# A change to a kernel

A Trainium2 kernel in raw Bass. Each change is traced through the code before it is run; then its result is given, and at the end why.

## The inputs

From the reference program:

~~~python
D_MODEL = 1024
BATCH = 1
SEQ = 512
DEPTH = 2
DEC_BATCH = 8
DEC_SEQ = 8
PAST_LEN = 4096
PAGE_SIZE = 128
N_MIXERS = 2
N_LAYERS_A = (DEPTH + 1) // 2
N_LAYERS_B = DEPTH // 2
PLE_DIM = 256
CONV_W = 4
D_RNN = 1536
N_BLOCKS_A = 6
BLOCK_A = D_RNN // N_BLOCKS_A
LRU_C = 8.0
INNER_M = 2 * D_MODEL
N_HEADS_M = 4
HEAD_DIM_M = INNER_M // N_HEADS_M
QKV_BLOCK = 4
N_QKV_BLOCKS = INNER_M // QKV_BLOCK
CHUNK_M = 64
D_FF = ((8 * D_MODEL + 3 * 256 - 1) // (3 * 256)) * 256
EPS = 1e-6
kernel_name = "hybrid_rglru_mlstm_decoder_step"
~~~

The reference program's inputs, by name, type and shape:

~~~text
x_prompt: float32 [1, 512, 1024]
x_sample: float32 [8, 8, 1024]
state_rglru_conv: float32 [1, 8, 3, 1536]
state_rglru_h: float32 [1, 8, 1536]
state_mlstm_conv: float32 [1, 8, 3, 2048]
state_mlstm_C: float32 [1, 8, 4, 512, 512]
state_mlstm_n: float32 [1, 8, 4, 512]
state_mlstm_m: float32 [1, 8, 4]
p_prompt: float32 [2, 1, 512, 256]
p_sample: float32 [2, 8, 8, 256]
norm_mix: float32 [2, 1024]
norm_ffn: float32 [2, 1024]
norm_final: float32 [1024]
rg_w_in: float32 [1, 1024, 3072]
rg_conv_w: float32 [1, 4, 1536]
rg_conv_b: float32 [1, 1536]
rg_w_r: float32 [1, 6, 256, 256]
rg_b_r: float32 [1, 1536]
rg_w_i: float32 [1, 6, 256, 256]
rg_b_i: float32 [1, 1536]
rg_lambda: float32 [1, 1536]
rg_w_out: float32 [1, 1536, 1024]
ml_w_in: float32 [1, 1024, 4096]
ml_conv_w: float32 [1, 4, 2048]
ml_conv_b: float32 [1, 2048]
ml_w_q: float32 [1, 512, 4, 4]
ml_w_k: float32 [1, 512, 4, 4]
ml_w_v: float32 [1, 512, 4, 4]
ml_w_gates: float32 [1, 6144, 8]
ml_b_gates: float32 [1, 8]
ml_norm: float32 [1, 2048]
ml_w_out: float32 [1, 2048, 1024]
ffn_w_up: float32 [2, 1024, 5632]
ffn_w_down: float32 [2, 2816, 1024]
ple_w_proj: float32 [2, 256, 1024]
ple_w_gate: float32 [2, 1024, 1024]
ple_b_gate: float32 [2, 1024]
~~~

## The kernel

This version passes the check below. Parts that the changes do not touch are left out, as marked.

~~~python
import itertools
from contextlib import ExitStack, contextmanager
import concourse.bass as bass
from concourse import mybir
F32 = mybir.dt.float32
F32R = mybir.dt.float32r
ALU = mybir.AluOpType
ACT = mybir.ActivationFunctionType
ds = bass.ds
P = 128
D_MODEL, SEQ, DEC_B, DEC_S = 1024, 512, 8, 8
N_STOK = DEC_B * DEC_S
GROUP_T = N_STOK // 2
T = SEQ + N_STOK
HALF_T = T // 2
HALF_TP = SEQ - HALF_T
D_RNN, INNER, D_FF, PLE = 1536, 2048, 2816, 256
CONV_W, TAIL = 4, 3
HEADS, HD = 4, 512
CX, CR, CI, CF = D_MODEL // P, D_RNN // P, INNER // P, D_FF // P
GROUPS = [(0, 8), (8, 8), (16, 6)]
EPS = 1e-6
SEG = TAIL + DEC_S
XB0 = TAIL + SEQ
WPAD = XB0 + DEC_B * SEG
WCONV = WPAD - TAIL
HSEG = 1 + DEC_S
WSCAN = SEQ + DEC_B * HSEG
NEG = -1.0e30
TOTAL = 484
RING = 4
FIRST = 1
UNITS = 8
CSLOTS = 6
HALVES = 2 * UNITS * HEADS
FORMS = {"11": (0, 0, 0), "12": (0, 1, 0), "22": (0, 1, 1), "s3": (0, 0, 1), "s1": (1, 0, 0), "s2": (1, 1, 0), "s4": (1, 2, 0)}
PRODUCTS = [("11", "x11"), ("12", "x21"), ("s2", "t2"), ("s3", "t3"), ("s1", "t1"), ("s4", "x22"), ("22", "t4")]
T_FORMS = ("t1", "t2", "t3", "t4")
UP_JOBS = [(g, j) for g, (_, gn) in enumerate(GROUPS) for j in range(gn // 2)]
FFN_SLABS = sum(8 * (gn // 2) + 4 * (gn // 2) for _, gn in GROUPS)
FFN_FIRST = (84, 84 + FFN_SLABS + 20 + 96)
GROUP_FIRST = [sum(12 * (gn // 2) for _, gn in GROUPS[:g]) for g in range(len(GROUPS))]
def seven(g, j):
    return g > 0 or j > 1
SEVEN_JOBS = [gj for gj in UP_JOBS if seven(*gj)]
def seven_first(layer, g, j):
    return FFN_FIRST[layer] + GROUP_FIRST[g] + 8 * j
SUM_SLABS = {seven_first(layer, g, j) + k + 1 for layer in range(2) for g, j in SEVEN_JOBS for k in range(4)}
LAYER_SUM_SLABS = 4 * len(SEVEN_JOBS)
SEVEN_STARTS = [(2, 0, 1, 3, 6, 4, 5, 7), (7, 0, 1, 6, 5, 2, 3, 4), (0, 4, 5, 6, 7, 1, 2, 3)]
FIRST_ORDER = [(0, 1, 2, 3, 4, 5, 6), (0, 1, 2, 3, 4, 5, 6), (0, 3, 4, 5, 1, 2, 6)]
DOWN_BANKS = [((0, 1, 6, 7), (2, 3, 4, 5)), ((0, 1, 6, 7), (2, 3, 4, 5))]
def seven_number(layer, g, j):
    return layer * len(SEVEN_JOBS) + SEVEN_JOBS.index((g, j))
def seven_banks(g, j):
    a, b, c, d, e, f, k, x = SEVEN_STARTS[g]
    for _ in range(j - (2 if g == 0 else 0)):
        a, b, c, d, e, f, k, x = d, f, k, e, x, b, c, a
    return (a, b, c, d, e, f, k), (tuple(sorted((x, a))), (b, c))
HI_SLOTS, LO_SLOTS, RAW_SLOTS = (0, 1), (2, 3), (4, 5)
STATES_STORED = [16 * (1 + len(range(slot, HALVES, CSLOTS))) for slot in range(CSLOTS)]
UNIT_BANKS = (4, 5, 6, 7)
VECS_LOADED = 16 * 7
ROWS_LOADED = 16 * 8
STATE_JOBS = 2
RG_N = 6
RG_SLABS = 10 * RG_N
DVE_SLABS = 4 * (RG_N - 1)
OUT_SLABS = (11, 1, 6, 6)
OUT_AHEAD = (5, 1, 6, 6)
def rg_slabs(s):
    return 0 if s == 0 else 10 * s - 2
def xb_use(s):
    return 2 * s if s else 1
def g_use(s):
    return 2 * s + 1
def r_use(b):
    return 2 * b + 2
# ... lines 79 to 86 stand in the diff
        return [("v0", (4,)), ("v1", (5,)), ("v2", (6,)), ("v3", (7,)), ("v4", (0,)), ("qt", UNIT_BANKS), ("gates", (2, 3)),
                ("qs", (1,)), ("gate_rows", (2, 3)), ("kt", UNIT_BANKS), ("ks", (0,)), ("vs", (4, 5)), ("sc0", (2,)), ("st", (6, 7)), ("sc13", (3,)),
                ("cols", (0,)), ("sel0", (1,)), ("sel2", (0,)), ("sc2s", (1,)), ("u0", UNIT_BANKS),
                ("r0", (2,)), ("r1", (3,)), ("r2", (1,)), ("r3", (2,)), ("pv0", (3,)), ("u1", UNIT_BANKS), ("pv1", (1,))] \
            + [(name, {"ds": (2,), "pv2": (3,), "pv3": (1,), "den": (3,), "cp0": (1,), "hp": (3,), "cp1": (2,), "cp2": (2,), "cn": (1,),
# ... lines 92 to 98 stand in the diff
DONE = {(h, name): i + 1 for i, (h, name, _) in enumerate(PIECES)}
DIAG_USED = [max(DONE[h, name] for name in ("v4", "qt", "qs", "kt", "ks", "vs")) for h in range(HEADS)]
def at(h, name):
    return BANKS[h, name][0]
FREED = {(h, name, b): sum(b in banks for _, _, banks in PIECES[:i + 1])
         for i, (h, name, own) in enumerate(PIECES) for b in own}
PROBS_AT = [0, 512, 896, 1152, 1280]
TOKEN_TILES = [(i * P, min(P, T - i * P)) for i in range(-(-T // P))]
class Tally:
    looped = None
    def __init__(self, step=1):
        self.step, self.at, self.k, self.j, self.per = step, 0, 0, None, 0
    def adv(self, n=1):
        if self.j is None:
            assert Tally.looped is None, "a tally that the loop doesn't know"
            self.at += n
        else:
            self.k += n
        return self.now()
    def now(self):
        if self.j is None or not self.per:
            return (self.at + self.k) * self.step
        return self.j * (self.per * self.step) + (self.at + self.k) * self.step
def is_zero(count):
    return isinstance(count, int) and count == 0
@contextmanager
def loop(eng, n, per):
    with eng.Fori(0, n) as j:
        Tally.looped = per
        for t, p in per.items():
            t.j, t.per, t.k = j, p, 0
        yield j
        for t, p in per.items():
            assert t.k == p, (t.k, p)
            t.j, t.k, t.at = None, 0, t.at + p * n
        Tally.looped = None
def hybrid_trunk(nc, I, O):
    ctx = ExitStack()
    with ctx:
        def sb_in(stack, name, shape, dt=F32):
            return stack.enter_context(nc.sbuf_tensor(name, shape, dt))
        def sb(name, shape, dt=F32):
            return sb_in(ctx, name, shape, dt)
        credits = {}
        def sem(name, credit=0):
            s = ctx.enter_context(nc.semaphore(name))
            credits[id(s)] = credit
            return s
        waits_passed = {}
        def give_credit(eng, *sems):
            for s in sems:
                eng.nop().then_inc(s, credits[id(s)])
        def stand_alone(eng):
            if Tally.looped is not None:
                eng.sem_inc(waits_passed[id(eng)])
        X = sb("X", [P, CX, T])
        RSTD = sb("RSTD", [P, T])
        SQUARE_SUM = sb("SQUARE_SUM", [P, 2, T])
        SQUARES = sb("SQUARES", [P, 2, T])
        IDENT = sb("IDENT", [P, P])
        ONES = sb("ONES", [P, P])
        VECS1 = sb("VECS1", [P, P])
        VECS2 = sb("VECS2", [P, P])
        LAM8 = sb("LAM8", [P, 3, CR])
        EPS_COL = sb("EPS_COL", [P, 1])
        RSTD_COLS = sb("RSTD_COLS", [P, 8])
        RG_STATE_IN = sb("RG_STATE_IN", [P, CR + 2, 32])
        RG_STATE_OUT = sb("RG_STATE_OUT", [P, CR, 36])
        ML_CONV_IN = sb("ML_CONV_IN", [P, CI, 24])
        ML_CONV_OUT = sb("ML_CONV_OUT", [P, CI, 27])
# ... lines 169 to 227 left out
        with ExitStack() as p0:
# ... lines 229 to 232 left out
            XC_HI, XC_LO = sb_in(p0, "XC_HI", [P, 2, T], F32R), sb_in(p0, "XC_LO", [P, 2, T], F32R)
# ... lines 234 to 314 left out
        ps = ctx.enter_context(nc.psum_tensor("ps", [P, 8, 512], F32))
# ... lines 316 to 327 left out
        act_step, dve_step, pool_step = sem("act_step"), sem("dve_step"), sem("pool_step")
# ... lines 329 to 356 left out
        piece_done = sem("piece_done")
# ... lines 358 to 400 left out
        def _(sp):
# ... lines 402 to 496 left out
            def ple(layer):
                for m in range(4):
                    slab(w_slab(I["ple_w_proj"][layer], 0, slice(m * 256, m * 256 + 256)))
                with loop(sp, 2, {lo_t: 8}) as j:
                    for m in range(2):
                        for k in range(4):
                            slab(w_slab(I["ple_w_gate"][layer], k, ds(j * 512 + m * 256, 256)))
# ... lines 504 to 518 left out
            with loop(sp, 4, {lo_t: 8}) as j:
                for m in range(2):
                    for k in range(4):
                        slab(w_slab(ml_in, k, ds(j * 512 + m * 256, 256)))
# ... lines 523 to 544 left out
            def spread_rows(h):
                for name in ("den", "ds"):
                    bank = at(h - 1, name)
                    sp.wait_ge(bank_freed[bank], FREED[h - 1, name, bank])
                sp.wait_ge(piece_done, DONE[h - 1, "ds"])
# ... lines 550 to 579 left out
            for g in range(2):
# ... lines 581 to 583 left out
                with loop(sp, 2, {lo_t: 8}) as j:
                    for m in range(2):
                        for k in range(4):
                            slab(w_slab(ml_out, 4 * g + k, ds(j * 512 + m * 256, 256)))
# ... lines 588 to 617 left out
        def _(pool):
# ... lines 619 to 662 left out
            def rg_pads(c0):
                pool.tensor_copy(
                    XB_PAD[:, :, XB0:XB0 + DEC_B * SEG].rearrange("p m (b t) -> p m b t", b=DEC_B)[:, :, :, 0:TAIL],
                    RG_STATE_IN[:, ds(c0, 2), 0:24].rearrange("p m (b t) -> p m b t", b=DEC_B)).then_inc(pads_ready, 1)
# ... lines 667 to 717 left out
            def g_lo(j, dst_h, dst_l, src):
                pool.tensor_tensor(dst_l[:, ds(j * 2, 2), :], src[:, :, :], dst_h[:, ds(j * 2, 2), :].bitcast(F32),
# ... lines 720 to 837 left out
            def values_lo(h):
                pool.wait_ge(v_high, h + 1)
                if not h:
                    pool.wait_ge(piece_done, DONE[h, "pv3"])
# ... lines 842 to 863 left out
            def small_lo(j, dst_h, dst_l):
                pool.wait_ge(y_hi, ys.adv())
                pool.tensor_tensor(dst_l[:, ds(j, 2), :], GATED[:, :, :], dst_h[:, ds(j, 2), :].bitcast(F32),
# ... lines 867 to 887 left out
        def _(act):
# ... lines 889 to 917 left out
            def prep(c0, gain, hi, norm=True):
                act.wait_ge(x_ready, xr.adv())
                stand_alone(act)
                for m in range(2):
                    if gain is None:
                        ins = act.activation(hi[:, ds(c0 + m, 1), :], X[:, ds(c0 + m, 1), :], ACT.Copy)
                    else:
                        ins = act.activation(hi[:, ds(c0 + m, 1), :], X[:, ds(c0 + m, 1), :], ACT.Copy,
                                             scale=VECS1[:, ds(gain + c0 + m, 1)])
                ins.then_inc(xn_hi, 1)
                if norm:
# ... lines 929 to 932 left out
                    act.activation(SQUARES[:, :, :], X[:, ds(c0, 2), :], ACT.Square).then_inc(sq_ready, 1)
# ... lines 934 to 1143 left out
            def gate(s, c, bias):
                return act.activation(GATE[:, c].rearrange("p (h n) -> p h n", h=2), psv[:, s, c, :, 0:HALF_T], ACT.Sigmoid,
                                      bias=VECS2[:, ds(bias, 1)])
# ... lines 1147 to 1299 left out
            def sample_values(h, g):
                act.wait_ge(piece_done, DONE[h, f"n{g}"])
                act.activation(NUM_ROWS[:, g, :], ps[:, 0, :], ACT.Copy).then_inc(bank_freed[0], 1)
            def squares(h):
                act.wait_ge(bank_freed[at(h, "pv3")], FREED[h, "pv3", at(h, "pv3")])
# ... lines 1305 to 1315 left out
            def square_denominators(h):
                for name in ("den", "ds"):
# ... lines 1318 to 1320 left out
            def prompt_normaliser(h):
                bank = at(h, "cn")
                act.wait_ge(piece_done, DONE[h, "cn"])
# ... lines 1324 to 1332 left out
                act.wait_ge(bank_freed[bank], FREED[h, "nt", bank])
                act.activation(N_Q[:, :, :], XC[:, 4 * h:4 * h + 4, SEQ:T], ACT.Square).then_inc(squares_s, 1)
            def gains(m):
                for c in range(2 * m, 2 * m + 2):
                    ins = act.activation(A_HI[:, c, :], X[:, c, :], ACT.Copy, scale=VECS1[:, G_MIX + 8 + c:G_MIX + 9 + c])
                ins.then_inc(xn_hi, 1)
            query(0, 0)
            query(0, 1)
            act.wait_ge(piece_done, DONE[0, "gates"])
            for hf in range(2):
                act.activation(SUMS[:, hf * HALF_T:hf * HALF_T + HALF_T], ps[:, 2 + hf, 0:HALF_T], ACT.Copy).then_inc(bank_freed[2 + hf], 1)
            link(act.activation(ABS_F[:, 0:P], IDENT[0:HEADS, :], ACT.Exp))
            act.wait_ge(f_ready, 1)
            link(act.activation(ABS_F[:, :], F_ROW[:, :], ACT.Abs))
            link(act.activation(ABS_F[:, :], ABS_F[:, :], ACT.Exp, scale=-1.0))
            act.activation(ABS_F[:, :], ABS_F[:, :], ACT.Ln, bias=1.0).then_inc(ln_ready, 1)
            sample_columns(0, "ks", K_T)
            sample_columns(0, "qs", Q_T)
            bank = at(0, "ks")
            act.wait_ge(bank_freed[bank], FREED[0, "ks", bank])
            for g in range(2):
                t0 = SEQ + g * GROUP_T
                for c in range(4):
                    ins = act.activation(
                        K_TOKENS[:, g, c, :].rearrange("p (j r t) -> p j r t", j=4, r=4),
                        K_T[:, c, t0:t0 + GROUP_T].rearrange("p (j t) -> p j t", j=4).unsqueeze(2).broadcast_to([P, 4, 4, DEC_S]), ACT.Copy)
            ins.then_inc(k_stack_in, 1)
            values_hi(0)
            act.activation(ONES_R[:, :], ONES[:, :], ACT.Copy).then_inc(ones_ready, 1)
            act.wait_ge(t1_ready, 1)
            act.activation(EXP_ROW[:, :], M_ROW[:, :], ACT.Exp, scale=-1.0)
            act.activation(OLD_W_ROW[:, :], OLD_W_ROW[:, :], ACT.Exp)
            link(act.activation(KEY_W_ROW[:, :], KEY_W_ROW[:, :], ACT.Exp))
            for g in range(2):
                ins = act.activation(
                    KEY_W_STACK[:, g, :].rearrange("p (j r t) -> p j r t", j=4, r=4)[:, :, 0:3, :],
                    KEY_W_ROW[:, SEQ + g * GROUP_T:SEQ + g * GROUP_T + GROUP_T].rearrange("p (j t) -> p j t", j=4)
                    .unsqueeze(2).broadcast_to([HEADS, 4, 3, DEC_S]), ACT.Copy)
            ins.then_inc(rows_ready, 1)
            key_stack(0)
            for h in range(HEADS):
                if h == 0:
                    bank = at(0, "sel2")
                    act.wait_ge(piece_done, DONE[0, "sel2"])
                    act.activation(SAMPLE_ROWS[:, :, :], ps[:, bank, 0:3 * N_STOK].rearrange("p (k t) -> p k t", k=3), ACT.Copy)\
                        .then_inc(bank_freed[bank], 1)
                    value_stack(0)
                    exps_(0)
                else:
                    for c in range(4):
                        query(h, c)
                    value(h, 0)
                    value(h, 1)
                    value_stack(h)
                    value(h, 2)
                    key_stack(h)
                    value(h, 3)
                    value(h, 4)
                    values_hi(h)
                    root_mean(h - 1, "hn", SEQ, N_STOK)
                    if h == HEADS - 1:
                        gains(0)
                        gains(1)
                    probs_hi(h)
                weighted_keys(h)
                if h == HEADS - 1:
                    gains(2)
                if h == 0:
                    act.wait_ge(rows_stored, 48)
# ... lines 1402 to 1408 stand in the diff
                square_denominators(h)
                prompt_state(h, 0)
                prompt_state(h, 1)
                root_mean(h, "hp", 0, SEQ)
                prompt_normaliser(h)
                if h + 1 < HEADS:
                    sample_columns(h + 1, "qs", Q_T)
                    sample_columns(h + 1, "ks", K_T)
                prompt_state(h, 2)
                sample_values(h, 1)
                if h == HEADS - 1:
                    for slot in HI_SLOTS:
                        act.wait_ge(c_stored[slot], STATES_STORED[slot])
                    for k in range(4):
                        split_hi()
                sample_end(h)
            for g in range(2):
                if g:
                    misc.adv(STATE_JOBS)
                    uses[0].adv()
                    uses[1].adv()
                with loop(act, 2, {**split_per(8), jobs: 8, uses[0]: 1, uses[1]: 1, blk: 2}) as j:
                    for m in range(2):
                        for k in range(4):
                            split_hi()
                        jobs.adv(4)
                        b = blk.adv()
                        act.wait_ge(psum_freed[m], uses[m].adv())
                        stand_alone(act)
                        act.activation(GATE[:, :, :], GATE[:, :, :], ACT.Sigmoid).then_inc(silu_done, 1)
                        act.wait_ge(y_ready, b)
                        stand_alone(act)
                        act.activation(B_HI[:, ds(4 * j + 2 * m, 2), :], GATED[:, :, :], ACT.Copy).then_inc(y_hi, 1)
                if g:
                    act.wait_ge(acc_clear, 4)
                else:
                    root_mean(HEADS - 1, "hn", SEQ, N_STOK)
                with loop(act, 2, {**split_per(8), jobs: 8, uses[0]: 1, uses[1]: 1,
                                   **({xr: 2, sq_t: 2} if g else {})}) as j:
                    for m in range(2):
                        for k in range(4):
                            split_hi()
                        jobs.adv(4)
                        uses[m].adv()
                        if g:
                            prep(4 * j + 2 * m, G_FFN + 8, A_HI)
            ffn(1, G_FFN + 8, A_HI, G_HI)
            last_ple(P_PROJ)
        @block.vector
        def _(dve):
            step, misc, jobs, hi_t, blk = Tally(), Tally(), Tally(), Tally(), Tally()
            uses = [Tally(), Tally()]
            ys = Tally()
            def link(ins):
                ins.then_inc(dve_step, 1)
                dve.wait_ge(dve_step, step.adv())
            def xn_lo(c0, gain, hi, lo):
                dve.wait_ge(xn_hi, hi_t.adv())
                if gain is None:
                    dve.tensor_tensor(lo[:, ds(c0, 2), :], X[:, ds(c0, 2), :], hi[:, ds(c0, 2), :].bitcast(F32),
                                      ALU.subtract).then_inc(xn_ready, 1)
                    return
                for m in range(2):
                    ins = dve.scalar_tensor_tensor(
                        lo[:, ds(c0 + m, 1), :], X[:, ds(c0 + m, 1), :], VECS1[:, ds(gain + c0 + m, 1)],
                        hi[:, ds(c0 + m, 1), :].bitcast(F32), ALU.mult, ALU.subtract)
                ins.then_inc(xn_ready, 1)
            def evac_padded(dst, s):
                R = RSTD[:, :]
# ... lines 1478 to 1486 left out
            def conv(src, dst, c0, V, cw, cb, per):
                for k in range(CONV_W):
                    for m in range(2):
                        o = dst[:, m, 0:WCONV]
                        wk = V[:, ds(cw + k * per + c0 + m, 1)]
                        if k == 0:
                            ins = dve.tensor_scalar(o, src[:, m, 0:WCONV], wk, V[:, ds(cb + c0 + m, 1)], ALU.mult, ALU.add)
# ... lines 1494 to 1567 left out
            def rg_xc_lo(s):
                dve.wait_ge(xc_hi, s + 1 + FIRST)
                xp, xs = xc_seg(s)
                hp, hs = tight(XC_HI)
                lp, ls = tight(XC_LO)
                dve.tensor_tensor(lp, xp, hp.bitcast(F32), ALU.subtract)
# ... lines 1574 to 1675 left out
            def add_to_x(n_slabs, s, c0, ready):
                dve.wait_ge(slab_used, jobs.adv(n_slabs) + 2 * RING)
                xx = pair4(X[:, ds(c0, 2), :])
# ... lines 1679 to 1743 left out
            def ahead(layer, g, j, part):
                if part == 0:
# ... lines 1746 to 1817 left out
            def ple(P_PROJ, gain, hi, lo):
# ... lines 1819 to 1822 left out
                with loop(dve, 2, {jobs: 8, uses[0]: 1, uses[1]: 1, hi_t: 2, step: 2, sq_sum: 2}) as j:
                    for m in range(2):
# ... lines 1825 to 1828 left out
                        link(dve.tensor_tensor(GATE[:, :, :], GATE[:, :, :], P_PROJ[:, ds(c0, 2), :], ALU.mult))
                        dve.tensor_tensor(X[:, ds(c0, 2), :], X[:, ds(c0, 2), :], GATE[:, :, :], ALU.add).then_inc(x_ready, 1)
# ... lines 1831 to 2031 left out
            def sample_denominators(h):
                bank = at(h, "ds")
                dve.wait_ge(piece_done, DONE[h, "ds"])
# ... lines 2035 to 2039 left out
                dve.wait_ge(bank_freed[bank], FREED[h, "ds", bank])
            def prompt_denominators(h):
                bank = at(h, "den")
                if h == 0:
                    dve.wait_ge(rows_spread, 16)
                dve.wait_ge(piece_done, DONE[h, "den"])
                link(dve.scalar_tensor_tensor(DEN[:, 0:SEQ], ps[:, bank, :], -1.0, EXP_NEG_M[:, 0:SEQ], ALU.mult, ALU.max))
                dve.tensor_tensor(DEN[:, 0:SEQ], ps[:, bank, :], DEN[:, 0:SEQ], ALU.max).then_inc(bank_freed[bank], 1)
                dve.wait_ge(bank_freed[bank], FREED[h, "den", bank])
# ... lines 2049 to 2056 left out
            for h in range(HEADS):
# ... lines 2058 to 2089 left out
                square_mean(h, "hp", 0, 0, SEQ)
# ... lines 2091 to 2116 left out
            for g in range(2):
                if g:
                    states()
                with loop(dve, 2, {jobs: 8, uses[0]: 1, uses[1]: 1, blk: 2, ys: 2}) as j:
                    for m in range(2):
# ... lines 2122 to 2129 left out
                        dve.tensor_tensor(GATED[:, :, :], GATE[:, :, :], XC[:, ds(8 * g + 4 * j + 2 * m, 2), :], ALU.mult)\
# ... lines 2131 to 2145 left out
        def _(pe):
# ... lines 2147 to 2153 left out
            def job(s, pairs, operand, before=None, first=0, last=None, own=False, hi_first=False):
                if first == 0:
                    use(s)
                for i in range(first, pairs if last is None else last):
# ... lines 2158 to 2160 left out
                    if hi_first and i == 0:
                        n = slabs.adv()
                        pe.wait_ge(hi_ready, n + DVE_SLABS + LAYER_SUM_SLABS)
                        for part in range(2):
                            if part:
                                pe.wait_ge(lo_ready, n + RING)
                            for k, m, h in itertools.product(range(2), range(2), range(2)):
# ... lines 2168 to 2170 left out
                                if part:
# ... lines 2172 to 2226 left out
            def between(i):
                pe.wait_ge(xn_ready, i + 1)
                if i == 2:
                    pe.wait_ge(rows_loaded, ROWS_LOADED)
                    use(1)
                    pe.transpose(ps[:, 4, P:P + 112], VEC_ROWS[0:112, 1, :], IDENT[0:112, 0:112])
                    pe.transpose(ps[:, 4, 256:384], N_IN_ROWS[:, :], IDENT[:, :])
                    for c in range(CR):
                        pe.transpose(ps[:, 5, c * 32:c * 32 + 32], RG_IN_ROWS[:, c * P:c * P + P], IDENT[0:32, 0:32])
                    for c in range(CI):
                        ins = pe.transpose(ps[:, 6, c * 24:c * 24 + 24], ML_IN_ROWS[:, c * P:c * P + P], IDENT[0:24, 0:24])
                    ins.then_inc(misc_done, 1)
                if i == 3:
                    use(1)
                    pe.wait_ge(diag_ready, 1)
                    for t0, n in TOKEN_TILES:
                        dst = ps[:, 4, t0:t0 + n] if t0 < SEQ else ps[:, 5, 0:n]
                        ins = pe.matmul(dst, ONES[0:n, :], DIAG[0:n, t0:t0 + n], start=True, stop=True)
                    ins.then_inc(misc_done, 1)
            job(0, 4, chunks(A_HI, A_LO), between)
# ... lines 2247 to 2383 left out
            def last_ple(P_HI, P_LO, hi, lo, xn0):
# ... lines 2385 to 2387 left out
                def between(i):
                    if i == 1:
                        use(1)
                        pe.wait_ge(xf_ready, 2)
                        for t in range(4):
                            for c in range(4):
                                ins = turn_out(t, c, 4 + t, c * P)
                        ins.then_inc(turned, 1)
                    if i == 2:
                        pe.wait_ge(xf_ready, 3)
                        pe.wait_ge(tile_sums, 1)
                        for c in range(4):
                            turn_out(4, c, 4, c * P)
                        for t in range(5):
                            if t % 2 == 0:
                                pe.wait_ge(tile_sums, 2 + t // 2)
                            for c in range(2):
                                ins = turn_out(t, 4 + c, 5 + t // 2, t % 2 * 2 * P + c * P)
                        ins.then_inc(turned, 1)
                job(0, 4, chunks(hi, lo), between)
# ... lines 2408 to 2454 left out
            def projection(h, name):
# ... lines 2456 to 2458 left out
                for c in range(4):
                    for j in range(4):
                        rows = slice(32 * j, 32 * j + 32)
                        ins = pe.matmul(ps[32 * c:32 * c + 32, UNIT_BANKS[j], :], QKV_DIAG[rows, "qk".index(name), c, rows], XC[rows, 4 * h + c, 0:SEQ],
# ... lines 2463 to 2492 left out
                        ins = pe.transpose(ps[:, bank, c * P:c * P + P], K_TOKENS[:, g, c, :], IDENT[:, :])
                done(h, "st", ins)
            def key_rows(h, i):
                bank = at(h, f"r{i}")
                take(h, f"r{i}")
                for j in range(4):
                    ins = pe.transpose(ps[:, bank, :].rearrange("p (c j x) -> p j c x", c=4, j=4)[:, j], K_T[:, j, i * P:i * P + P], IDENT[:, :])
                done(h, f"r{i}", ins)
            def scores(h, i, bank, c0):
                for c in range(4):
                    ins = pe.matmul(ps[:, bank, c0:c0 + SEQ - i * P], K_T[:, c, i * P:i * P + P], Q_T[:, c, i * P:SEQ], start=c == 0, stop=c == 3)
                return ins
            def first_scores(h):
                for name in ("qt", "kt"):
                    for bank in BANKS[h, name]:
                        pe.wait_ge(bank_freed[bank], FREED[h, name, bank])
                take(h, "sc0")
                done(h, "sc0", scores(h, 0, at(h, "sc0"), 0))
            def scores_13(h):
                take(h, "sc13")
                scores(h, 1, at(h, "sc13"), 0)
                done(h, "sc13", scores(h, 3, at(h, "sc13"), 384))
            def scores_2s(h):
                take(h, "sc2s")
                bank = at(h, "sc2s")
                scores(h, 2, bank, 0)
                for name in ("qs", "ks"):
                    pe.wait_ge(bank_freed[at(h, name)], FREED[h, name, at(h, name)])
                for c in range(4):
                    ins = pe.matmul(ps[0:N_STOK, bank, 2 * P:2 * P + N_STOK], K_T[:, c, SEQ:T], Q_T[:, c, SEQ:T], start=c == 0, stop=c == 3)
                done(h, "sc2s", ins)
            def unit(h, u):
                g, kc = divmod(u, 4)
                n = 2 * UNITS * h + 2 * u
                if u == 0:
                    pe.wait_ge(q_old_ready, h + 1)
                if kc == 0:
                    take(h, f"n{g}")
                for half in range(2):
                    pe.wait_ge(c_loaded[(n + half) % CSLOTS], 16 * ((n + half) // CSLOTS + 1))
                for j in range(4):
                    ins = pe.matmul(ps[32 * j:32 * j + 32, 0, :], Q_OLD[:, kc, 4 * g + j, :], C_HALVES[:, (n + j // 2) % CSLOTS, j % 2, :],
                                    start=kc == 0, stop=kc == 3)
                if kc == 3:
                    done(h, f"n{g}", ins)
                if u == 0:
                    for name in ("st", "vs"):
                        for bank in BANKS[h, name]:
                            pe.wait_ge(bank_freed[bank], FREED[h, name, bank])
                take(h, f"u{u}")
                for j in range(4):
                    ins = pe.matmul(ps[:, 4 + j, :], KW_STACK[32 * j:32 * j + 32, g, kc * P:kc * P + P], V_STACK[32 * j:32 * j + 32, g, :],
                                    start=True, stop=True)
                done(h, f"u{u}", ins)
            def weighted(h, v, between=None):
                bank = at(h, f"pv{v}")
                if v == 0:
                    for name in ("sc0", "sc13", "sc2s"):
                        pe.wait_ge(bank_freed[at(h, name)], FREED[h, name, at(h, name)])
                take(h, f"pv{v}")
                if h:
                    if v == 0:
                        pe.wait_ge(probs_high, 4 * h)
                        pe.wait_ge(v_low, 4 * h + 4)
                    cols = slice(v * P, v * P + P)
                    for part in range(3):
                        if v == 0 and part == 2:
                            pe.wait_ge(probs_low, 4 * h)
                        for i in range(4):
                            own = slice(PROBS_AT[i], PROBS_AT[i + 1])
# ... lines 2563 to 2570 stand in the diff
                    ins = pe.matmul(ps[:, bank, i * P:SEQ], V_ROWS[:, i, v * P:v * P + P], PROBS[:, PROBS_AT[i]:PROBS_AT[i + 1]],
                                    start=i == 0, stop=i == 3)
                    if between and i < 3:
                        between(i)
                done(h, f"pv{v}", ins)
            def denominators(h):
                bank = at(h, "den")
                take(h, "den")
                if h:
                    pe.wait_ge(ones_ready, 1)
                    for part, t in enumerate((P_HI_OF[h], PROBS_LO)):
                        for i in range(4):
                            ins = pe.matmul(ps[:, bank, i * P:SEQ], ONES_R[:, :], t[:, PROBS_AT[i]:PROBS_AT[i + 1]],
                                            start=i == 0 and part == 0, stop=i == 3 and part == 1)
                    done(h, "den", ins)
                    return
                for i in range(4):
                    ins = pe.matmul(ps[:, bank, i * P:SEQ], ONES[:, :], PROBS[:, PROBS_AT[i]:PROBS_AT[i + 1]], start=i == 0, stop=i == 3)
                done(h, "den", ins)
            def sample_sums(h, part):
                bank = at(h, "ds")
                if part == 0:
                    take(h, "ds")
                    pe.wait_ge(nq_ready, h + 1)
                    pe.matmul(ps[:, bank, 0:N_STOK], ONES[0:N_STOK, :], own_probs[h % 2], start=True, stop=False)
                    for c in range(4):
                        pe.matmul(ps[:, bank, 0:N_STOK], ONES[:, :], N_Q[:, c, :], start=False, stop=c == 3)
                else:
                    for kb in range(2 * part - 2, 2 * part):
                        for g in range(2):
                            c0 = N_STOK + 8 * kb + 4 * g
                            ins = pe.matmul(ps[:, bank, c0:c0 + 4], KW_STACK[:, g, kb * P:kb * P + P].bitcast(F32), KEY_SEL[:, g, :],
                                            start=True, stop=True)
                    if part == 2:
                        done(h, "ds", ins)
            def state_passes(h, kc, i, bank, parts):
                keys = slice(kc * P, kc * P + P)
                for part in parts:
                    k, v = ((K_HI[:, i, keys], v_hi(h, i)), (K_LO[:, i, keys], v_hi(h, i)),
                            (K_HI[:, i, keys], V_LO[:, i, :]))[part]
                    if part == 2 and kc == 0:
                        pe.wait_ge(v_low, 4 * h + i + 1)
                    ins = pe.matmul(ps[:, bank, :], k, v, start=i == 0 and part == 0, stop=i == 3 and part == 2)
                return ins
            def prompt_state(h, kc, between=None):
                bank = at(h, f"cp{kc}")
                if h or kc:
                    take(h, f"cp{kc}")
                if h and kc == 0:
                    states_of_high_values(h)
                for i in range(4):
                    ins = state_passes(h, kc, i, bank, (0, 1, 2) if kc else (2,))
                    if between and i < 3:
                        between(i)
                done(h, f"cp{kc}", ins)
            def states_of_high_values(h):
                bank = at(h, "cp0")
                pe.wait_ge(v_high, h + 1)
                pe.wait_ge(k_high, 4 * h + 4)
                for part in range(2):
                    if part:
                        pe.wait_ge(k_low, h + 1)
                    for i in range(4):
                        state_passes(h, 0, i, bank, (part,))
            def prompt_sums(h):
                bank = at(h, "cn")
                take(h, "cn")
                pe.wait_ge(k_sums, h + 1)
                for kc in range(4):
                    ins = pe.matmul(ps[:, bank, kc:kc + 1], SUMS[:, kc * P:kc * P + P], ONES[:, 0:1], start=True, stop=True)
                done(h, "cn", ins)
# ... lines 2642 to 2652 left out
                    c0 = v * N_STOK
                    pe.matmul(ps[:, nbank, c0:c0 + N_STOK], V_ROWS[0:N_STOK, 4, v * P:v * P + P], own_probs[h % 2], start=True, stop=False, skip_group_check=True)
                    for g in range(2):
                        ins = pe.matmul(ps[:, nbank, c0 + g * GROUP_T:c0 + g * GROUP_T + GROUP_T], NUM_ROWS[:, g, v * P:v * P + P], own,
                                        start=False, stop=g == 1, skip_group_check=True)
                done(h, "nt", ins)
            def square_sum(h, name, c0, n, src, ready):
                bank = at(h, name)
                take(h, name)
                pe.wait_ge(ready, h + 1)
                done(h, name, pe.matmul(ps[:, bank, c0:c0 + n], ONES[:, :], src, start=True, stop=True))
            def prompt_squares(h):
                square_sum(h, "hp", 0, SEQ, Q_T[:, 0, 0:SEQ], sums_p)
            pe.wait_ge(et_ready, 1)
            pe.wait_ge(psum_freed[0], uses[0].now())
            gates(XM, CI, (0, 4, 8), xm_copied)
            pe.wait_ge(psum_freed[1], uses[1].now())
            for i in range(5):
                value(0, i)
            gates(XM, CI, (12,), xm_copied)
            gates(XC, 0, (0, 4, 8), xc_silu)
            projection(0, "q")
            done(0, "gates", gates(XC, 0, (12,), xc_silu))
            sample_projection(0, "q")
            take(0, "gate_rows")
            pe.wait_ge(gate_sel, 1)
            for hf in range(2):
                ins = pe.matmul(ps[0:36, 2 + hf, 0:HALF_T], GATE_SEL[:, :], SUMS[:, hf * HALF_T:hf * HALF_T + HALF_T], start=True, stop=True)
            done(0, "gate_rows", ins)
            projection(0, "k")
            sample_projection(0, "k")
            value_stack(0)
            first_scores(0)
            sample_key_rows(0)
            scores_13(0)
            take(0, "cols")
            pe.wait_ge(rows_ready, 1)
            for i, (t0, n) in enumerate(TOKEN_TILES):
                for k, t in enumerate((A_ROW, KEY_W_ROW)):
                    pe.transpose(ps[0:n, 0, i * 8 + 4 * k:i * 8 + 4 * k + 4], t[:, t0:t0 + n], IDENT[0:4, 0:4])
            for g in range(2):
                ins = pe.transpose(ps[:, 0, 40 + 4 * g:44 + 4 * g], KEY_W_STACK[:, g, :], IDENT[0:4, 0:4])
            done(0, "cols", ins)
            broadcast("sel0", MAX_ROW)
            sample_broadcasts()
            scores_2s(0)
            for h in range(HEADS):
                if h == 0:
                    unit(0, 0)
                    for i in range(4):
                        key_rows(0, i)
                    weighted(0, 0)
                    unit(0, 1)
                    weighted(0, 1)
                else:
                    projection(h, "q")
                    value(h, 0)
                    value(h, 1)
                    value_stack(h)
                    projection(h, "k")
                    value(h, 2)
                    square_sum(h - 1, "hn", 0, N_STOK, N_Q[:, 0, :], sums_s)
                    sample_key_rows(h)
                    value(h, 3)
                    value(h, 4)
                    first_scores(h)
                    unit(h, 0)
                    scores_13(h)
                    scores_2s(h)
                    unit(h, 1)
# ... lines 2723 to 2732 stand in the diff
                if h:
                    prompt_state(h, 0)
                    unit(h, 5)
                else:
                    take(h, "cp0")
                    states_of_high_values(h)
                    unit(h, 5)
                    prompt_state(h, 0)
                prompt_state(h, 1)
                prompt_squares(h)
                unit(h, 6)
                def small_products(i):
                    if i == 0:
                        prompt_sums(h)
                    elif h + 1 < HEADS:
                        sample_projection(h + 1, "qk"[i - 1])
                prompt_state(h, 2, small_products)
                unit(h, 7)
                state_and_numerators(h)
            def states():
                use(0)
                pe.wait_ge(bank_freed[at(HEADS - 1, "ds")], FREED[HEADS - 1, "ds", at(HEADS - 1, "ds")])
                pe.wait_ge(bank_freed[at(HEADS - 1, "cn")], FREED[HEADS - 1, "cn", at(HEADS - 1, "cn")])
                for c in range(CR):
                    pe.transpose(ps[0:36, c // 4, (c % 4) * P:(c % 4) * P + P], RG_STATE_OUT[:, c, :], IDENT[:, :])
                pe.transpose(ps[:, 3, 0:P], N_SAMPLES[:, :, :, :].rearrange("p b h k -> p (b h k)"), IDENT[:, :])
                pe.transpose(ps[0:16, 3, P:2 * P], N_PROMPT[:, :, :].rearrange("p h k -> p (h k)"), IDENT[:, :]).then_inc(misc_done, 1)
                use(1)
                for c in range(CI):
                    ins = pe.transpose(ps[0:27, 4 + c // 4, (c % 4) * P:(c % 4) * P + P], ML_CONV_OUT[:, c, :], IDENT[:, :])
                ins.then_inc(misc_done, 1)
            y0 = y_done[0]
            for g in range(2):
                if g:
                    states()
                if g == 0:
                    for b in range(4):
                        pe.wait_ge(bank_freed[b], max(n for (_, _, at), n in FREED.items() if at == b))
                    job(0, 4, chunks(A_HI, A_LO), lambda i: pe.wait_ge(xn_ready, 16 + i + 1), hi_first=True)
                    square_sum(HEADS - 1, "hn", HALF_T, N_STOK, N_Q[:, 0, :], sums_s)
                    pe.wait_ge(bank_freed[7], FREED[HEADS - 1, "u7", 7])
                    job(1, 4, chunks(A_HI, A_LO))
                    for s in range(2):
                        job(s, 4, chunks(A_HI, A_LO))
                else:
                    with loop(pe, 2, {slabs: 8, uses[0]: 1, uses[1]: 1}) as j:
                        for s in range(2):
                            job(s, 4, chunks(A_HI, A_LO))
                with loop(pe, 2, {slabs: 8, uses[0]: 1, uses[1]: 1}) as j:
                    for s in range(2):
                        job(s, 4, chunks(B_HI, B_LO), lambda i: pe.wait_ge(y_lo, y0 + 4 * g + i + 1 + FIRST))
            y_done[0] += 8
            ffn(1, A_HI, A_LO, G_HI, G_LO, 12, 20)
            last_ple(P_HI, P_LO, A_HI, A_LO, 24)
_OUTS = [("y_prompt", (1, 512, 1024)), ("y_sample", (8, 8, 1024)),
         ("rg_conv_p", (1, 1, 3, 1536)), ("rg_h_p", (1, 1, 1536)), ("ml_conv_p", (1, 1, 3, 2048)),
         ("ml_C_p", (1, 1, 4, 512, 512)), ("ml_n_p", (1, 1, 4, 512)), ("ml_m_p", (1, 1, 4)),
         ("rg_conv_s", (1, 8, 3, 1536)), ("rg_h_s", (1, 8, 1536)), ("ml_conv_s", (1, 8, 3, 2048)),
         ("ml_C_s", (1, 8, 4, 512, 512)), ("ml_n_s", (1, 8, 4, 512)), ("ml_m_s", (1, 8, 4))]
def kernel(**inputs):
    import numpy as _np
    import concourse.bacc as _bacc
    from concourse import mybir as _mybir
    from concourse.bass_utils import run_bass_kernel_spmd as _run
    nc = _bacc.Bacc("TRN2", target_bir_lowering=False, num_devices=1, dynamic_dma_scratch_size=1024)
    arrays, ins, outs = {}, {}, {}
    for name in inputs:
        a = _np.ascontiguousarray(inputs[name])
        arrays[f"in_{name}_dram"] = a
        ins[name] = nc.dram_tensor(f"in_{name}_dram", a.shape, _mybir.dt.from_np(a.dtype), kind="ExternalInput").ap()
# ... lines 2803 to 2807 left out
~~~

## The check

Each version is built for the chip and then run in the instruction-level simulator with its race detector on. The run must end, and the outputs must be finite and agree with the reference within bounds. A version can fail by a data race, a semaphore race, a deadlock, NaN or inf, wrong values, a read of memory that it has not written, or a refusal by the build. The simulator fills memory that was never written with NaN and refuses most reads of bytes that still belong to an earlier tile. The race detector takes semaphore waits and drains, with what follows from them, as order. Queue order serves between TensorE's matmuls and transposes, except in the row-tile case below; on another engine it does not order a compute instruction's write after an earlier compute instruction's read, whatever the distance. It also counts as data races, when nothing orders them, two engines on one PSUM bank and 32-partition quadrant, reads included; two matmuls from different row tiles of one tiling mode into one bank and quadrant; and two Pool instructions in which different Q7 cores both read or both write the same 16 partitions, the cores being counted from each operand's start partition. A wait on an engine's compute instruction covers its earlier compute instructions. Most reads of SBUF or PSUM bytes last written under another tensor's name are refused, padding included.

## Change 1, to the kernel above

~~~diff
--- before.py
+++ after.py
@@ -79,8 +79,10 @@
 def i_use(b):
     return 2 * b + 3 if b < RG_N - 1 else 2 * RG_N
 def head_order(h):
-    tail = [("u2", UNIT_BANKS), ("ds", (1,)), ("pv2", (2,)), ("n0", (0,)), ("u3", UNIT_BANKS), ("pv3", (3,)), ("den", (2,)),
-            ("u4", UNIT_BANKS)] + [("cp0", (3,)), ("u5", UNIT_BANKS)][::1 if h else -1] + [("cp1", (1,)), ("hp", (2,)), ("u6", UNIT_BANKS), ("cn", (3,))] \
+    middle = [("u2", UNIT_BANKS), ("ds", (1,)), ("pv2", (2,)), ("n0", (0,)), ("u3", UNIT_BANKS), ("pv3", (3,)), ("den", (2,))]
+    if h:
+        middle = [("u2", UNIT_BANKS), ("pv1", (3,)), ("n0", (0,)), ("u3", UNIT_BANKS), ("ds", (1,)), ("pv2", (2,)), ("pv3", (3,)), ("den", (2,))]
+    tail = middle + [("u4", UNIT_BANKS)] + [("cp0", (3,)), ("u5", UNIT_BANKS)][::1 if h else -1] + [("cp1", (1,)), ("hp", (2,)), ("u6", UNIT_BANKS), ("cn", (3,))] \
         + [("next qs", (2,)), ("next ks", (3,))] * (h + 1 < HEADS) \
         + [("cp2", (1,)), ("n1", (0,)), ("u7", UNIT_BANKS), ("cp3", (1,)), ("nt", (2,))]
     if h == 0:
@@ -92,7 +94,7 @@
                        "next qs": (3,), "next ks": (1,)}.get(name, banks)) for name, banks in tail]
     return [("qt", UNIT_BANKS), ("v0", (3,)), ("v1", (2,)), ("vs", (0, 1)), ("kt", UNIT_BANKS), ("v2", (2,)),
             ("hn", (3,)), ("st", (4, 5)), ("v3", (2,)), ("v4", (6,)), ("sc0", (1,)), ("u0", UNIT_BANKS), ("sc13", (2,)), ("sc2s", (3,)),
-            ("u1", UNIT_BANKS), ("r0", (1,)), ("r1", (2,)), ("r2", (3,)), ("r3", (1,)), ("pv0", (2,)), ("pv1", (3,))] + tail
+            ("u1", UNIT_BANKS), ("r0", (1,)), ("r1", (2,)), ("r2", (3,)), ("r3", (1,)), ("pv0", (2,))] + tail
 PIECES = [(h + {"hn": -1, "next qs": 1, "next ks": 1}.get(name, 0), name.split()[-1], banks)
           for h in range(HEADS) for name, banks in head_order(h)] + [(HEADS - 1, "hn", (4,))]
 BANKS = {(h, name): banks for h, name, banks in PIECES}
@@ -1402,7 +1404,10 @@
                 for v in range(4):
                     prompt_values(h, v)
                     key_hi(h, v)
-                sample_values(h, 0)
+                    if h and v == 1:
+                        sample_values(h, 0)
+                if not h:
+                    sample_values(h, 0)
                 squares(h)
                 if h == HEADS - 1:
                     gains(3)
@@ -2563,8 +2568,8 @@
                             a, b = ((v_hi(h, i)[:, cols], P_HI_OF[h][:, own]), (V_LO[:, i, cols], P_HI_OF[h][:, own]),
                                     (v_hi(h, i)[:, cols], PROBS_LO[:, own]))[part]
                             ins = pe.matmul(ps[:, bank, i * P:SEQ], a, b, start=i == 0 and part == 0, stop=i == 3 and part == 2)
-                        if between:
-                            between(part)
+                            if between and i == 1:
+                                between(part)
                     done(h, f"pv{v}", ins)
                     return
                 for i in range(4):
@@ -2723,10 +2728,13 @@
                     for i in range(4):
                         key_rows(h, i)
                     weighted(h, 0)
+                unit(h, 2)
+                if h:
                     weighted(h, 1)
-                unit(h, 2)
+                    unit(h, 3)
                 weighted(h, 2, lambda i: sample_sums(h, i))
-                unit(h, 3)
+                if not h:
+                    unit(h, 3)
                 weighted(h, 3)
                 denominators(h)
                 unit(h, 4)
~~~

### Trace

1. The diff, hunk by hunk.
- Hunk 1, `head_order`: a new `middle` list. For h = 0 it equals the old start of `tail`. For h > 0 the order is u2, pv1 (3), n0 (0), u3, ds (1), pv2 (2), pv3 (3), den (2). It feeds `PIECES`, `DONE`, `FREED`, `piece_done` and `bank_freed`.
- Hunk 2: `("pv1", (3,))` leaves the h > 0 head list, since it now stands in `middle`.
- Hunk 3, ACT: for h > 0, `sample_values(h, 0)` moves into the v loop after `key_hi(h, 1)`. It touches bank 0, `NUM_ROWS`, `bank_freed[0]`.
- Hunk 4, PE `weighted`: `between(part)` is called after the matmul with i == 1 instead of after the part. It touches banks 1 and 2.
- Hunk 5, PE head loop for h > 0: old order pv0, pv1, unit 2, pv2 with ds, unit 3, pv3; new order pv0, unit 2, pv1, unit 3, pv2 with ds, pv3. It touches banks 0 to 7.

2. Does the order of the PE `done` calls match `PIECES`? Head 0: unit(0,1), pv1, u2, ds, pv2, then unit 3 gives n0 (`if kc == 3: done(h, f"n{g}")`) and u3, then pv3, den. This is the old order. Head 1 to 3: pv0, u2, pv1, then unit 3 gives n0 and u3. In `weighted(h, 2)`, `done(h, "ds")` comes at part 2, i = 1, and `done(h, "pv2")` after i = 3. Then pv3, den, u4. That is the list of `middle` term for term. `DONE` and `FREED` are computed from `PIECES`, so waits written with them follow.

3. Did the per-bank order change? For h > 0:
- Bank 0: vs, n0, n1.
- Bank 1: vs, sc0, r0, r3, ds, cp1.
- Bank 2: r1, pv0, pv2, den.
- Bank 3: sc2s, r2, pv1, pv3, cp0.
- Banks 4 to 7: u1, u2, u3, u4.
Each sequence equals the old one, so every `FREED` count keeps its value. Only the global `DONE` numbers of pv1, u2, ds, pv2, n0 and u3 shift. With pv0 at n, the old numbers were pv1 n+1, u2 n+2, ds n+3, pv2 n+4, n0 n+5, u3 n+6. The new ones are u2 n+1, pv1 n+2, n0 n+3, u3 n+4, ds n+5, pv2 n+6. From pv3 at n+7 nothing moves.

4. Hunk 4: do the accumulation groups disturb each other? pv2 accumulates in bank 2 with `start=i == 0 and part == 0`. `sample_sums` writes bank 1 only. The Trainium skill, PSUM — Partial Sum Buffer, states that a first matmul clears the written-bits of its own bank alone, so bank 2 keeps its bits. `between` is still called once per part, with 0, 1, 2. Inside bank 1 the part 0 group ends with `stop=c == 3` before the `start=True` matmuls of parts 1 and 2, which clear bits and leave data. `ins` in `weighted` is local, so `done(h, "pv2", ins)` still rides the i = 3, part 2 matmul. No group is broken.

5. Can the ACT order deadlock? For h > 0 ACT runs pv0, key_hi 0, pv1, key_hi 1, `sample_values(h, 0)`, pv2, and so on. `sample_values` waits `DONE[h, "n0"]` = n+3. PE reaches that in unit 3 after `c_loaded` for halves 16h+6 and 16h+7, and after `take(h, "pv1")`, which needs r2 to free bank 3. r2 had to be freed before pv1 in the old order too, so it cannot depend on `key_hi(h, 2)` unless `prompt_values(h, 1)` was already stuck there. The n0 wait is therefore reachable as far as ACT goes.

6. The state ring. `CSLOTS` = 6. For h = 1, unit 2 has n = 20, slots 2 and 3, count 16·4 = 64. Unit 3 has n = 22, slots 4 and 5, count 64; these slots held halves 16 and 17 of unit 0. Unit 2 needs halves 14 and 15, from unit 7 of the previous head. For h = 3, unit 3 has n = 54, slots 0 and 1, count 160, reusing unit 0's slots again. So unit 3's loads depend on unit 0 being updated and stored, which is far earlier in every queue.

7. The evacuation of the unit banks. `take(h, "u2")` now comes before pv1 and needs u1 freed; `take(h, "u3")` now comes before ds and pv2 and needs u2 freed. The question is whether the engine that frees u1 first waits on pv1, or the engine that frees u2 first waits on ds or pv2. The printed DVE function `sample_denominators` waits `DONE[h, "ds"]`. If DVE called it before its update for u2, PE would stop at `take(h, "u3")` and DVE at the ds wait. In the old order u2 was done at n+2, before ds at n+3, so a DVE order that follows PE puts u2 first. pv1 and pv2 are waited on through ACT's `prompt_values`, and the printed ACT head loop has no unit update. The DVE head loop (lines 2058 to 2089) is left out, so the printed lines show no such cycle and do not exclude one.

8. Orders that the old numbering gave for free. A wait on `DONE[u2]` used to cover pv1; a wait on `DONE[n0]` or `DONE[u3]` used to cover ds and pv2. After the n0 wait ACT writes `NUM_ROWS[:, 0, :]` and reads bank 0; neither is an operand of ds or pv2. A u3 update writes `C_HALVES` slots, which pv2 and ds do not read. ds reads `N_Q`, `KW_STACK`, `KEY_SEL`, `own_probs`. ACT's later write of `N_Q` follows `FREED[h, "nt"]`, and `squares` waits on pv3's bank, at n+7 or later. `values_lo` and `spread_rows` name `DONE[h, "pv3"]` and `DONE[h - 1, "ds"]` directly. These all still cover ds, and all but `DONE[h - 1, "ds"]` cover pv2.

9. The earlier write of `NUM_ROWS[:, 0, :]` against its last reader. PE reads it in the nt matmuls of head h−1. ACT waits `DONE[h, "n0"]`, a later PE piece. The Trainium skill, TensorE: Matmul & The Clock Gate, states that matmuls start and end in program order, and the check lets a wait cover an engine's earlier instructions. That wait closes the write after read. An alias of `NUM_ROWS` onto bytes used by `key_hi(h, 2)` or `key_hi(h, 3)` would stand in the allocation lines, which are left out.

10. Bank 0 and its semaphore. Unit 3's first matmuls end the n0 group begun in unit 0, with pv1 in bank 3 between them. ACT reads bank 0 only after n+3, while PE writes banks 4 to 7, 2 and 1. The next PE write to bank 0 follows `take(h, "n1")` in unit 4. The `bank_freed[0]` increments remain vs, n0, n1, and n0's follows PE work that followed the vs release, so no count can be met by a different increment.

11. Row tiles. Unit matmuls use 32-row tiles into banks 4 to 7, one bank each, behind `take`. pv1 and pv2 use full tiles on banks 3 and 2. `sample_sums` part 0 uses `ONES[0:N_STOK, :]` on bank 1, starting at partition 0 like its neighbours. No two row tiles meet in one bank through the new interleaving. No operand, shape or allocation is new.

12. Weighing. The piece list, the PE order and the ACT order agree, per-bank sequences are unchanged, and values are computed by the same matmuls. The riskiest new access is the earlier ACT copy from bank 0 into `NUM_ROWS`, closed by `act.wait_ge(piece_done, DONE[h, f"n{g}"])`. The one open risk is a deadlock at `take(h, "u3")` or `take(h, "u2")` through the DVE order of step 7, followed by a race from a lost implied order. Neither follows from printed lines, so the version is expected to pass.

Verdict before the run: it passes the check (chance of passing: 77 in 100).

### Result

The version passed the check.

## Why change 1 passed

A near version failed with a data race:

~~~text
PsumBankConflict: PSUM bank conflict (core 0): DVE READ(ps) and the earlier PE WRITE(ps) both use PSUM bank 1, partitions 0-31, and nothing orders them: the earlier instruction is PE instruction #6968 and engine DVE is only synchronized with PE instructions through #6964.
Prior Instruction I-15878 :  PE Matmult out=[dt.float32@ps_set+604:[[4096, 128], [1, 4]]] in=[dt.float32@RG_STATE_IN_set+196:[[448, 128], [1, 4]], dt.float32@KW_STACK_set+896:[[1024, 128], [1, 128]]] start_tensor_calc=True stop_tensor_calc=True tile_size=(128, 128) tile_position=(0, 0)  update:S[piece_done]++1
[cut]
~~~

From that version to this one:

~~~diff
--- before.py
+++ after.py
@@ -2569,6 +2569,6 @@
                                     (v_hi(h, i)[:, cols], PROBS_LO[:, own]))[part]
                             ins = pe.matmul(ps[:, bank, i * P:SEQ], a, b, start=i == 0 and part == 0, stop=i == 3 and part == 2)
-                        if between:
-                            between(part)
+                            if between and i == 1:
+                                between(part)
                     done(h, f"pv{v}", ins)
                     return
~~~

`DONE` numbers the pieces in `PIECES` order, ds one before pv2. `piece_done` rises in the order of the matmuls that carry the increments; the Trainium skill, TensorE: Matmul & The Clock Gate, states that matmuls start and end in program order. So ds's last matmul must be issued before pv2's last.

`if between and i == 1:` secures that: `sample_sums(h, 2)` follows matmul i = 1 of part 2, and pv2's increment rides i = 3.

In the near version `between(part)` followed the whole part, so pv2's last matmul preceded the last four ds matmuls and its increment already met `DONE[h, "ds"]`. The message fits: `ps_set+604` is 512 + 92, with c0 = 64 + 8·3 + 4, and `KW_STACK_set+896` is 512 + 384, so I-15878 is the last ds matmul. DVE was synchronized through #6964, four short of #6968. The reader is likely `sample_denominators`. The message and the skill, PSUM — Partial Sum Buffer, agree that two unordered engines may not share a bank and quadrant.

The kernel before the change had the same swapped increments. There n0 and u3 followed pv2, and an earlier DVE wait on a later piece likely covered ds; those lines are left out. The chip: not run.

The trace in hindsight. Step 2 decided it by placing ds "at part 2, i = 1" and pv2 after i = 3. Its stated test, the order of the `done` calls, is too weak: the near version calls them in the same order and raced. Step 4 checked the moved `between` for accumulation groups and missed its purpose. Step 8 saw that n0 and u3 no longer cover ds but did not follow this to DVE's read of bank 1. Its appeal to `values_lo` carries no weight for the reordered heads, since the printed wait on `DONE[h, "pv3"]` stands under `if not h:`. Step 12 ranked the `NUM_ROWS` copy riskiest; the near run points to ds. Steps 7 and 9 rested on left-out lines; the pass settles the deadlock and alias doubts for the simulator.

To carry over. When pieces that share one counting semaphore are reordered, compare the numbered list with the issue order of the instructions that carry the increments, not with the order of the calls that attach them. Check this above all where one piece is interleaved inside another, since a wait on a later piece may have hidden a swapped pair.
